# Deferring the first RMSNorm: raw tokens are transposed and projected, and the per-token factor is applied when projections leave PSUM; start-up order is rearranged to match

A Trainium2 kernel in Tile, reviewed for correctness before it was run.

## The reference

~~~python
import jax, jax.numpy as jnp
from jax import lax
import numpy as np
D_MODEL = 1024
BATCH = 1
SEQ = 256
DEPTH = 1
CHUNK = 64
QBLOCK = 128
SB_HEADS = 8
SB_HEAD_DIM = 64
SB_WIDTH = SB_HEADS * SB_HEAD_DIM
HG_HEADS = 8
HG_KDIM = 64
HG_VDIM = 64
HG_WIDTH = HG_HEADS * HG_KDIM
HG_VWIDTH = HG_HEADS * HG_VDIM
N_BRANCHES = 2
N_GROUPS = 4
EXPERTS_PER_GROUP = 4
N_EXPERTS = N_GROUPS * EXPERTS_PER_GROUP
TOP_K_INNER = 2
D_EXPERT = 512
IN_COLS = 3 * SB_WIDTH + 2 * HG_WIDTH + 2 * HG_VWIDTH + N_BRANCHES * D_MODEL
EPS = 1e-6
kernel_name = 'hybrid_stickbreak_hgrn2_hmoe'
def rmsnorm(x, g):
    xf = x.astype(jnp.float32)
    var = jnp.mean(xf * xf, axis=-1, keepdims=True)
    return (xf * lax.rsqrt(var + EPS) * g.astype(jnp.float32)).astype(x.dtype)
def stick_breaking_attention(q, k, v):
    b, h, s, dh = q.shape
    nb = s // QBLOCK
    scale = dh ** -0.5
    key_pos = jnp.arange(s)
    q_blocks = q.reshape(b, h, nb, QBLOCK, dh).transpose(2, 0, 1, 3, 4)
    def one_block(args):
        q_blk, blk = args
        z = jnp.einsum('bhqd,bhkd->bhqk', q_blk, k, preferred_element_type=jnp.float32) * scale
        q_pos = blk * QBLOCK + jnp.arange(QBLOCK)
        mask = key_pos[None, :] < q_pos[:, None]
        log_beta = jax.nn.log_sigmoid(z)
        log_keep = jnp.where(mask, jax.nn.log_sigmoid(-z), 0.0)
        later = jnp.concatenate([log_keep[..., 1:], jnp.zeros_like(log_keep[..., :1])], axis=-1)
        log_survive = lax.cumsum(later, axis=3, reverse=True)
        a = jnp.where(mask, jnp.exp(log_beta + log_survive), 0.0)
        return jnp.einsum('bhqk,bhkd->bhqd', a.astype(v.dtype), v)
    out = lax.map(one_block, (q_blocks, jnp.arange(nb)))
    return out.transpose(1, 2, 0, 3, 4).reshape(b, h, s, dh)
def hgrn2_chunk_scan(q, k, log_f, v):
    b, s, h, dk = q.shape
    dv = v.shape[-1]
    nc = s // CHUNK
    def to_chunks(t):
        return t.reshape(b, nc, CHUNK, h, t.shape[-1]).transpose(1, 0, 3, 2, 4)
    causal = jnp.tril(jnp.ones((CHUNK, CHUNK), dtype=bool))
    def step(state, xs):
        qc, kc, gc, vc = xs
        cum = jnp.cumsum(gc, axis=2)
        diff = cum[:, :, :, None, :] - cum[:, :, None, :, :]
        decay = jnp.exp(jnp.where(causal[:, :, None], diff, -jnp.inf))
        scores = jnp.einsum('bhtk,bhsk,bhtsk->bhts', qc, kc, decay)
        o = (jnp.einsum('bhts,bhsv->bhtv', scores, vc)
             + jnp.einsum('bhtk,bhkv->bhtv', qc * jnp.exp(cum), state))
        last = cum[:, :, -1, :]
        state = (state * jnp.exp(last)[..., None]
                 + jnp.einsum('bhsk,bhsv->bhkv', kc * jnp.exp(last[:, :, None, :] - cum), vc))
        return state, o
    init = jnp.zeros((b, h, dk, dv), jnp.float32)
    _, out = lax.scan(step, init, (to_chunks(q), to_chunks(k), to_chunks(log_f), to_chunks(v)))
    return out.transpose(1, 0, 3, 2, 4).reshape(b, s, h, dv)
def mixer_sublayer(x, ln1_g, w_in, w_branch_sb, w_branch_hg, hg_norm_g, lb, w_out):
    f32 = jnp.float32
    bsz, s, _ = x.shape
    h = rmsnorm(x, ln1_g)
    proj = h @ w_in
    widths = [SB_WIDTH] * 3 + [HG_WIDTH] * 2 + [HG_VWIDTH] * 2 + [D_MODEL]
    splits = np.cumsum(widths).tolist()
    q_sb, k_sb, v_sb, q_hg, f_hg, i_hg, g_hg, gate_sb, gate_hg = jnp.split(proj, splits, axis=-1)
    def sb_heads(t):
        return t.reshape(bsz, s, SB_HEADS, SB_HEAD_DIM).transpose(0, 2, 1, 3)
    y_sb = stick_breaking_attention(sb_heads(q_sb), sb_heads(k_sb), sb_heads(v_sb))
    y_sb = y_sb.transpose(0, 2, 1, 3).reshape(bsz, s, SB_WIDTH)
    f = lb + (1.0 - lb) * jax.nn.sigmoid(f_hg.astype(f32))
    def hg_heads(t):
        return t.reshape(bsz, s, HG_HEADS, -1)
    o = hgrn2_chunk_scan(hg_heads(jax.nn.silu(q_hg.astype(f32))), hg_heads(1.0 - f),
                         hg_heads(jnp.log(f)), hg_heads(i_hg.astype(f32)))
    o = o * lax.rsqrt(jnp.mean(o * o, axis=-1, keepdims=True) + EPS)
    o = o.reshape(bsz, s, HG_VWIDTH) * hg_norm_g.astype(f32) * jax.nn.silu(g_hg.astype(f32))
    y_hg = o.astype(x.dtype)
    merged = (jax.nn.sigmoid(gate_sb) * (y_sb @ w_branch_sb)
              + jax.nn.sigmoid(gate_hg) * (y_hg @ w_branch_hg))
    return x + merged @ w_out
def hier_moe(h, w_rg, b_rg, w_re, b_re, w_gate, w_up, w_down):
    f32 = jnp.float32
    bsz, s, d = h.shape
    t = h.reshape(-1, d)
    n = t.shape[0]
    g_logits = (t @ w_rg).astype(f32) + b_rg.astype(f32)
    p_group = jax.nn.softmax(g_logits, axis=-1)
    g_idx = jnp.argmax(g_logits, axis=-1)
    w_grp = jnp.take_along_axis(p_group, g_idx[:, None], axis=1)
    e_logits = ((t @ w_re).astype(f32) + b_re.astype(f32)).reshape(n, N_GROUPS, EXPERTS_PER_GROUP)
    in_group = jnp.take_along_axis(e_logits, g_idx[:, None, None], axis=1)[:, 0]
    top_v, top_i = lax.top_k(in_group, TOP_K_INNER)
    w_sel = jax.nn.softmax(top_v, axis=-1) * w_grp
    expert_ids = g_idx[:, None] * EXPERTS_PER_GROUP + top_i
    combine = jnp.sum(jax.nn.one_hot(expert_ids, N_EXPERTS, dtype=f32) * w_sel[..., None], axis=1)
    y = jnp.zeros((n, d), f32)
    for e in range(N_EXPERTS):
        a = jax.nn.silu(t @ w_gate[e]) * (t @ w_up[e])
        y = y + combine[:, e:e + 1] * (a @ w_down[e]).astype(f32)
    return y.astype(h.dtype).reshape(bsz, s, d)
def setup_inputs(seed: int = 0) -> dict:
    key = jax.random.key(seed)
    ks = jax.random.split(key, 17)
    f32 = jnp.float32
    def nrm(k, shape, scale):
        return jax.random.normal(k, shape, f32) * scale
    return {
        'x': nrm(ks[0], (BATCH, SEQ, D_MODEL), 1.0),
        'ln1_g': 1.0 + nrm(ks[1], (DEPTH, D_MODEL), 0.02),
        'w_in': nrm(ks[2], (DEPTH, D_MODEL, IN_COLS), D_MODEL ** -0.5),
        'w_branch_sb': nrm(ks[3], (DEPTH, SB_WIDTH, D_MODEL), SB_WIDTH ** -0.5),
        'w_branch_hg': nrm(ks[4], (DEPTH, HG_VWIDTH, D_MODEL), HG_VWIDTH ** -0.5),
        'hg_norm_g': 1.0 + nrm(ks[5], (DEPTH, HG_VWIDTH), 0.02),
        'hg_lb_logits': nrm(ks[6], (DEPTH + 1, HG_WIDTH), 0.1),
        'w_out': nrm(ks[7], (DEPTH, D_MODEL, D_MODEL), D_MODEL ** -0.5),
        'ln2_g': 1.0 + nrm(ks[8], (DEPTH, D_MODEL), 0.02),
        'w_router_group': nrm(ks[9], (DEPTH, D_MODEL, N_GROUPS), D_MODEL ** -0.5),
        'b_router_group': nrm(ks[10], (DEPTH, N_GROUPS), 0.01),
        'w_router_expert': nrm(ks[11], (DEPTH, D_MODEL, N_EXPERTS), D_MODEL ** -0.5),
        'b_router_expert': nrm(ks[12], (DEPTH, N_EXPERTS), 0.01),
        'w_exp_gate': nrm(ks[13], (DEPTH, N_EXPERTS, D_MODEL, D_EXPERT), D_MODEL ** -0.5),
        'w_exp_up': nrm(ks[14], (DEPTH, N_EXPERTS, D_MODEL, D_EXPERT), D_MODEL ** -0.5),
        'w_exp_down': nrm(ks[15], (DEPTH, N_EXPERTS, D_EXPERT, D_MODEL), D_EXPERT ** -0.5),
        'final_g': 1.0 + nrm(ks[16], (D_MODEL,), 0.02),
    }
def reference(x, ln1_g, w_in, w_branch_sb, w_branch_hg, hg_norm_g, hg_lb_logits, w_out, ln2_g,
              w_router_group, b_router_group, w_router_expert, b_router_expert,
              w_exp_gate, w_exp_up, w_exp_down, final_g):
    lb_all = jnp.cumsum(jax.nn.softmax(hg_lb_logits.astype(jnp.float32), axis=0), axis=0)
    for l in range(DEPTH):
        x = mixer_sublayer(x, ln1_g[l], w_in[l], w_branch_sb[l], w_branch_hg[l], hg_norm_g[l],
                           lb_all[l], w_out[l])
        x = x + hier_moe(rmsnorm(x, ln2_g[l]), w_router_group[l], b_router_group[l],
                         w_router_expert[l], b_router_expert[l],
                         w_exp_gate[l], w_exp_up[l], w_exp_down[l])
    return rmsnorm(x, final_g)
_drawn_inputs = setup_inputs
def setup_inputs(seed=0):
    import zlib
    import numpy as np
    out = dict(_drawn_inputs(seed))
    spreads = {}
    factors = {'hg_norm_g': 5.07,
     'hg_lb_logits': 3.515,
     'ln2_g': 3.441,
     'b_router_group': 5.835,
     'b_router_expert': 6.584,
     'final_g': 2.864}
    for name, (base, spread) in spreads.items():
        noise = np.random.default_rng([zlib.crc32(name.encode()), seed]).standard_normal(out[name].shape)
        drawn = base * np.exp(spread * noise) if base else spread * noise
        out[name] = __import__('jax').numpy.asarray(drawn.astype(out[name].dtype))
    for name, factor in factors.items():
        out[name] = (out[name] * factor).astype(out[name].dtype)
    return out
~~~

## The kernel before

This version passed the check below.

Parts that the change does not touch are left out, as marked.

~~~python
import contextlib
from contextlib import ExitStack
import concourse.bass as bass
import concourse.tile as tile
from concourse import mybir
from concourse.masks import make_identity
from concourse._compat import with_exitstack
F32 = mybir.dt.float32
F32R = mybir.dt.float32r
BF16 = mybir.dt.bfloat16
I32 = mybir.dt.int32
AF = mybir.ActivationFunctionType
ALU = mybir.AluOpType
AX = mybir.AxisListType
PSUM = bass.MemoryType.PSUM
P = 128
NTOK = 256
D = 1024
KT = D // P
NE = 16
DE = 512
CAP = 64
EPS = 1e-6
THRESH = CAP
@with_exitstack
def hybrid_kernel(ctx: ExitStack, tc: tile.TileContext, x, ln1_g, w_in, w_bsb, w_bhg, hg_norm_g,
                  hg_lb, w_out, ln2_g, w_rg, b_rg, w_re, b_re, w_gate, w_up, w_down, final_g, out):
    nc = tc.nc
    cp = ctx.enter_context(tc.tile_pool(name="cp", bufs=1))
    bp = ctx.enter_context(tc.tile_pool(name="bp", bufs=1, reuse_waits="tile"))
    ps = ctx.enter_context(tc.tile_pool(name="ps", bufs=1, space=PSUM, reuse_waits="tile"))
# ... lines 32 to 38 left out
    def nosync(ins, after):
        tc.add_manual_dep(ins, after.name, mybir.DependencyInfo(
            mybir.DependencyClass.NoSync, mybir.DependencyReason.DATA), reason="table order")
    def act_set(name):
        ld = nc.scalar.preload_act_table_set(name).ins
        for i in special + barrier:
            nosync(ld, i)
        special.clear()
        barrier[:] = [ld]
    def act(out_, in_, func, **kw):
        i = nc.scalar.activation(out_, in_, func, **kw)
        if func in (AF.Exp, AF.Ln, AF.Sigmoid, AF.Silu):
            for b in barrier:
                nosync(i.ins, b)
            special.append(i.ins)
        return i
    EXPLN, SIGM, SILU = "natural_log_exp_and_others", "sigmoid_and_others", "silu_and_others"
    ctx.enter_context(tc.manual_schedule(engines={mybir.EngineType.PE}))
    def blk(tag, shape, dt=F32, name=None):
        return bp.tile([P] + list(shape), dt, name=name or tag, tag=tag)
    act_set(EXPLN)
    x2 = blk("x", [2, D], name="x2")
    xv = x.rearrange("(t p) d -> p t d", p=P)
    for t in range(2):
        nc.sync.dma_start(x2[:, t], xv[:, t])
    rowt = blk("w0", [2, P], name="rowt")
    rowa, rows = rowt[0:8, 0], rowt[0:20, 1]
    nc.scalar.dma_start(rowa, ln1_g.rearrange("(k p) -> k p", p=P))
    nc.scalar.dma_start(rows[0:8], hg_lb.rearrange("r (k p) -> (r k) p", p=P))
    nc.scalar.dma_start(rows[8:12], hg_norm_g.rearrange("(k p) -> k p", p=P))
    nc.scalar.dma_start(rows[12:20], ln2_g.rearrange("(k p) -> k p", p=P))
    ident = cp.tile([P, P], F32, name="ident")
    make_identity(nc, ident)
    epst = cp.tile([P, 1], F32, name="epst")
    nc.vector.memset(epst, EPS)
    LV = [1, 2, 4, 8, 16, 32, 64]
    cst = blk("cst", [2048], name="cst")
    m02 = cst[:, 0:384]
    trineg, negone, bones = (cst[:, 384 + P * i:384 + P * (i + 1)] for i in range(3))
    tro = cp.tile([P, 2, P], F32R, name="tro")
    trir, oner = tro[:, 0], tro[:, 1]
    idr = trir
    bone2 = cst[:, 768:770]
    lmask = cst[:, 896:896 + 64 * len(LV)].rearrange("p (l n) -> p l n", n=64)
    nc.gpsimd.memset(m02, 1.0)
    for c0 in (0, 256):
# ... lines 85 to 87 left out
    nc.gpsimd.affine_select(trineg, trineg, [[-1, P]], ALU.is_ge, 0.0, base=0, channel_multiplier=1)
    nc.vector.memset(negone, -1.0)
    nc.vector.tensor_copy(oner, negone)
    nc.vector.tensor_copy(trir, trineg)
    nc.vector.memset(bones, 0.0)
# ... lines 93 to 104 left out
    iota1 = cp.tile([P, CAP], F32, name="iota1")
    nc.gpsimd.iota(iota1, [[1, CAP]], base=1, channel_multiplier=0,
                   allow_small_or_imprecise_dtypes=True)
    trib = cp.tile([P, P], BF16, name="trib")
    nc.gpsimd.memset(trib, 1.0)
    nc.gpsimd.affine_select(trib, trib, [[1, P]], ALU.is_gt, 0.0, base=0, channel_multiplier=-1)
    oneb = cp.tile([P, P], BF16, name="oneb")
    nc.vector.memset(oneb, 1.0)
    ltri = cp.tile([P, 4, 4], F32, name="ltri")
    nc.gpsimd.memset(ltri, 1.0)
    nc.gpsimd.affine_select(ltri, ltri, [[1, 4], [-1, 4]], ALU.is_gt, 0.0, base=0, channel_multiplier=0)
    def warm(n, tag):
        pw = ps.tile([P, P], F32, name="warm%d" % warm.n, tag=tag)
        warm.n += 1
        for i in range(n):
            nc.tensor.matmul(pw, ident, ident, start=True, stop=True)
    warm.n = 0
    warm(8, "A1")
    g1c = cp.tile([P, 8], F32, name="g1c")
    cols = cp.tile([P, 20], F32, name="cols")
    pcol = ps.tile([P, 32], F32, name="pcol", tag="D0")
    nc.tensor.transpose(pcol[:, 0:8], rowa, ident[:8, :8])
    marks = {"g1c": nc.vector.tensor_copy(g1c, pcol[:, 0:8]).ins}
    warm(5, "A1")
    def rms_scale(dst, ss, n, nm):
        v = cp.tile(list(ss.shape), F32, name="v_" + nm)
        y = cp.tile(list(ss.shape), F32, name="y_" + nm)
        act(y, ss, AF.Ln, bias=epst, scale=1.0 / n)
        nc.vector.tensor_scalar(v, ss, -0.5 / n, -0.5 * EPS, ALU.mult, ALU.add)
        act(y, y, AF.Exp, scale=-0.5)
        nc.vector.tensor_scalar(v, y, y, v, ALU.mult, ALU.mult)
        nc.vector.tensor_scalar(dst, v, 1.5, y, ALU.add, ALU.mult)
    ring = ["r%d" % i for i in range(3)]
    state = {"n": 0, "tags": list(ring)}
    def load(src, shape, tag=None, parts=1):
        tags = state["tags"]
        load.n += 1
        if tag is None:
            tag = tags[state["n"] % len(tags)]
            state["n"] += 1
        w = blk(tag, shape, name="wt%d" % load.n)
        if parts == 1:
            nc.sync.dma_start(w, src)
        return w
    load.n = 0
    def split(raw, shape, k, pieces=1, pool=()):
        split.n += 1
        h = blk("sh%d" % (split.n % 2), shape, F32R, name="h%s" % k)
        l = blk("sl%d" % (split.n % 2), shape, F32R, name="l%s" % k)
        n = shape[0] // pieces
        for i in range(pieces):
            sl = slice(i * n, i * n + n)
            if pieces == 4 and i >= 2:
                nc.vector.tensor_copy(h[:, sl], raw[:, sl])
            else:
                marks["split"] = act(h[:, sl], raw[:, sl], AF.Copy).ins
            low = (nc.gpsimd if i in pool else nc.vector).tensor_sub(l[:, sl], raw[:, sl], h[:, sl].bitcast(F32))
        marks["low"] = low.ins
        return h, l
    split.n = 0
    def mm3(dst, pairs):
        n = len(pairs)
        for i, ((ah, al), (bh, bl)) in enumerate(pairs):
            nc.tensor.matmul(dst, ah, bh, start=i == 0, stop=False)
            nc.tensor.matmul(dst, ah, bl, start=False, stop=False)
            nc.tensor.matmul(dst, al, bh, start=False, stop=i == n - 1)
    wv = w_in.rearrange("(k p) c -> p k c", p=P)
    COLS = [8, 9, 6, 7, 12, 13, 0, 2, 1, 3]
    WIDE = [4, 10, 14, 16, 18, 20]
    NCH = len(COLS)
    NUN = NCH + 2 * len(WIDE)
    chunks = {}
    def pre(n):
        if NCH <= n < NUN:
            c, kh = WIDE[(n - NCH) // 2], (n - NCH) % 2
            raw = load(wv[:, 4 * kh:4 * kh + 4, c * 256:c * 256 + 512], [4, 512])
            chunks[n] = split(raw, [4, 512], "p%d_%d" % (c, kh), pieces=2)
        elif n < NCH:
            c = COLS[n]
            raw = load(wv[:, :, c * 256:(c + 1) * 256], [KT, 256])
            chunks[n] = split(raw, [KT, 256], "p%d" % c, **({"pieces": 4, "pool": (0, 1, 3)} if n == 0 else {"pieces": 2}))
    hTH = blk("tH", [KT, NTOK], F32R, "hTH")
    hTL = blk("tL", [KT, NTOK], F32R, "hTL")
    xn = blk("m0", [2, D], name="xn")
    ss1 = cp.tile([P, 2], F32, name="ss1")
    marks["xn"] = marks["g1c"]
    for t in range(2):
        with tc.issue_after(marks["xn"]):
            act(xn[:, t], x2[:, t], AF.Square, accum_out=ss1[:, t:t + 1])
            rms_scale(ss1[:, t:t + 1], ss1[:, t:t + 1], D, "n1%d" % t)
            marks["xn"] = nc.vector.tensor_scalar_mul(xn[:, t], x2[:, t], ss1[:, t:t + 1]).ins
    with tc.issue_after(marks["xn"]):
        pre(0)
    pts = [ps.tile([P, 2, NTOK], F32, name="pt%d" % k2, tag=["B0", "B1", "C0", "C1"][k2]) for k2 in range(4)]
    for t in range(2):
        for k in range(KT):
            nc.tensor.transpose(pts[k // 2][:, k % 2, t * P:(t + 1) * P], xn[:, t, k * P:(k + 1) * P], ident)
    for k2 in range(4):
        for k in (2 * k2, 2 * k2 + 1):
            marks["hT"] = act(hTH[:, k], pts[k2][:, k % 2], AF.Copy, scale=g1c[:, k:k + 1]).ins
        for k in (2 * k2, 2 * k2 + 1):
            marks["hL"] = nc.vector.scalar_tensor_tensor(hTL[:, k], pts[k2][:, k % 2], g1c[:, k:k + 1],
                                                         hTH[:, k].bitcast(F32), ALU.mult, ALU.subtract).ins
    gsb = blk("gs", [2, D], name="gsb")
    ghg = blk("gh", [2, D], name="ghg")
    qkT = blk("m0", [2, 4, NTOK], name="qkT")
    vv = blk("m1", [2, 2, 512], name="vv")
    QZ = blk("m2", [4, 2, NTOK], name="QZ")
    kf = blk("m3", [2, 4, NTOK], name="kf")
    kS, fE = kf[:, 0], kf[:, 1]
    esg = blk("m4", [2, 4, NTOK], name="esg")
    sgt = esg[:, 1]
    qk0 = esg[:, 0]
    with tc.issue_after(marks["low"]):
        nc.gpsimd.memset(QZ, 0.0)
    qs = blk("m5", [4, NTOK], name="qs")
    ngc, g2c = cols[:, 8:12], cols[:, 12:20]
    lb = cp.tile([P, 4], F32, name="lb")
    oml = cp.tile([P, 4], F32, name="oml")
    def vectors():
        pcol = ps.tile([P, 32], F32, name="pcol2", tag="D0")
        nc.tensor.transpose(pcol[:, 0:20], rows, ident[:20, :20])
        nc.vector.tensor_copy(cols, pcol[:, 0:20])
        lbm = cp.tile([P, 4], F32, name="lbm")
        nc.vector.tensor_max(lbm, cols[:, 0:4], cols[:, 4:8])
        lbe = cp.tile([P, 2, 4], F32, name="lbe")
# ... lines 231 to 235 left out
        nc.vector.tensor_mul(lb, lbe[:, 0], lbm)
        nc.vector.tensor_scalar(oml, lb, -1.0, 1.0, ALU.mult, ALU.add)
        nc.vector.tensor_scalar_mul(ngc, ngc, -0.5)
    pps = {}
    def wide(n, t):
        g, kh = (n - NCH) // 2, (n - NCH) % 2
        wh, wl = chunks[n]
        if kh == 0:
            pps[g, t] = ps.tile([P, 512], F32, name="pv%d_%d" % (g, t), tag="A%d" % t)
        pp = pps[g, t]
        sl = slice(t * P, (t + 1) * P)
        for k in range(4):
            hh, hl = hTH[:, 4 * kh + k, sl], hTL[:, 4 * kh + k, sl]
            nc.tensor.matmul(pp, hh, wh[:, k], start=kh == k == 0, stop=False)
            nc.tensor.matmul(pp, hh, wl[:, k], start=False, stop=False)
            nc.tensor.matmul(pp, hl, wh[:, k], start=False, stop=kh == 1 and k == 3)
        return pp
    def half(n, m):
        wh, wl = chunks[n]
        if m == 0:
            pps[n] = ps.tile([P, 2, 256], F32, name="pp%d" % n, tag="A%d" % (n % 2))
        pp = pps[n]
        if n == 0:
            for i, (w, h) in enumerate(((wh, hTH), (wh, hTL), (wl, hTH))) if m == 0 else ():
                for k in range(KT):
                    for j in range(2):
                        nc.tensor.matmul(pp[:, j], w[:, k, j * P:j * P + P], h[:, k], start=i == k == j == 0,
                                         stop=i == 2 and k == KT - 1, skip_group_check=True)
            return pp
        sl = slice(m * P, (m + 1) * P)
        mm3(pp[:, m], [((wh[:, k, sl], wl[:, k, sl]), (hTH[:, k], hTL[:, k])) for k in range(KT)])
        return pp
    def ev_f(i, pp):
        sl = slice(2 * i, 2 * i + 2)
        act(fE[:, sl], pp, AF.Sigmoid)
        for j in range(2 * i, 2 * i + 2):
            nc.vector.tensor_scalar(fE[:, j], fE[:, j], oml[:, j:j + 1], lb[:, j:j + 1], ALU.mult, ALU.add)
        nc.vector.tensor_scalar(kS[:, sl], fE[:, sl], -1.0, 1.0, ALU.mult, ALU.add)
    def ev_q(i, pp):
        sl = slice(2 * i, 2 * i + 2)
        act(qs[:, sl], pp, AF.Sigmoid)
        nc.vector.tensor_mul(qs[:, sl], qs[:, sl], pp)
        nc.gpsimd.tensor_mul(qk0[:, sl], qs[:, sl], kS[:, sl])
        for h in range(2):
            r = slice(h * 64, h * 64 + 64)
            nc.vector.tensor_mul(QZ[r, sl, h], qs[r, sl], fE[r, sl])
    def ev_g(i, pp):
        sl = slice(2 * i, 2 * i + 2)
        act(sgt[:, sl], pp, AF.Sigmoid)
        for j in range(2):
            nc.vector.scalar_tensor_tensor(sgt[:, 2 * i + j], pp[:, j], ngc[:, 2 * i + j:2 * i + j + 1],
                                           sgt[:, 2 * i + j], ALU.mult, ALU.mult)
    at = blk("m6", [2, 8, P], name="at")
    m7 = blk("m7", [2, 1024], name="m7")
    ax = m7[:, 0].rearrange("p (h n) -> p h n", h=8)
    dg = cp.tile([P, 2, 8], F32, name="dg")
    E = {1: fE.rearrange("p a n -> p (a n)")}
    ebuf = m7[:, 1]
    def diag():
        pd = ps.tile([P, 2, 4, 2], F32, name="pd", tag="C0")
        for t in range(2):
            for hp in range(4):
                nc.tensor.matmul(pd[:, t, hp], qk0[:, hp, t * P:(t + 1) * P], bone2, start=True, stop=True)
        nc.vector.tensor_copy(dg, pd.rearrange("p t a b -> p t (a b)"))
        for t in range(2):
            nc.gpsimd.tensor_mul(at[:, t], ident[:, None, :].to_broadcast([P, 8, P]),
                                 dg[:, t, :, None].to_broadcast([P, 8, P]))
    def level(i):
        B = LV[i]
        n = 64 // B
        for t in range(2):
            pl = ps.tile([P, 4, 2, 64], F32, name="pl%d_%d" % (i, t), tag="C%d" % t)
            for hp in range(4):
                rv = QZ[:, hp, :, t * P:(t + 1) * P].rearrange("p h (n two b) -> p h n two b", two=2, b=B)
                nc.tensor.matmul(pl[:, hp], kS[:, hp, t * P:(t + 1) * P], rv[:, :, :, 1, :],
                                 start=True, stop=True)
            av = at[:, t].rearrange("p h (n two b) -> p h n two b", two=2, b=B)[:, :, :, 1, :]
            nc.vector.copy_predicated(
                av,
                lmask[:, i].bitcast(I32).rearrange("p (n b) -> p n b", b=B)[:, None].to_broadcast([P, 8, n, B]),
                pl.rearrange("p a h (n b) -> p (a h) n b", b=B))
        nb = 256 // B // 2
        ev = E[B].rearrange("p (n two) -> p n two", two=2)
        kv = kS.rearrange("p a (n two b) -> p (a n) two b", two=2, b=B)[:, :, 0, :]
        marks["pool"] = nc.gpsimd.tensor_mul(kv, kv, ev[:, :, 1:2].to_broadcast([P, 4 * nb, B])).ins
        for h in range(2):
            r = slice(h * 64, h * 64 + 64)
            qv = QZ[r, :, h].rearrange("p a (n two b) -> p a n two b", two=2, b=B)[:, :, :, 1, :]
            e4 = E[B][r].rearrange("p (a n two) -> p a n two", a=4, two=2)[:, :, :, 0:1]
            nc.gpsimd.tensor_mul(qv, qv, e4.to_broadcast([64, 4, nb, B]))
        if B < 64:
            sz = 4 * nb
            E[2 * B] = ebuf[:, 1024 - 2 * sz:1024 - sz]
            nc.gpsimd.tensor_mul(E[2 * B], ev[:, :, 0], ev[:, :, 1])
    def cross():
        for g in range(2):
            pl = ps.tile([P, 2, 2, P], F32, name="px%d" % g, tag="C%d" % g)
            for j in range(2):
                hp = 2 * g + j
                nc.tensor.matmul(pl[:, j], kS[:, hp, 0:P], QZ[:, hp, :, P:256], start=True, stop=True)
            nc.vector.tensor_copy(ax[:, 4 * g:4 * g + 4], pl.rearrange("p a h n -> p (a h) n"))
    yhgs = []
    ysb = blk("ys", [2, 4, NTOK], F32R, "ysb")
    osb = blk("m5", [2, 4, NTOK], name="osb")
    pos, pms = {}, {}
    def hg_o(g):
        po = pos[g] = ps.tile([P, 2, NTOK], F32, name="po%d" % g, tag="C%d" % g)
        for j in range(2):
            hp = 2 * g + j
            for vt, src, c0, st, en in ((0, lambda hd: at[:, 0, hd], 0, True, True),
                                        (1, lambda hd: at[:, 1, hd], P, True, False),
                                        (0, lambda hd: ax[:, hd], P, False, True)):
                for h in range(2):
                    hd = 2 * hp + h
                    nc.tensor.matmul(po[h * 64:h * 64 + 64, j, c0:c0 + P], vv[:, 1, vt, hd * 64:hd * 64 + 64],
                                     src(hd), start=st, stop=en)
        s = slice(2 * g, 2 * g + 2)
        act(osb[:, 0, s], po, AF.Copy)
        nc.gpsimd.tensor_mul(osb[:, 1, s], osb[:, 0, s], osb[:, 0, s])
    def hg_m(g):
        s = slice(2 * g, 2 * g + 2)
        pm = ps.tile([P, 2, NTOK], F32, name="pm%d" % g, tag="B%d" % g)
        nc.tensor.matmul(pm, bones, osb[:, 1, s], start=True, stop=True)
        if not yhgs:
            yhgs.append([blk(tg, [4, NTOK], F32R, "yhg" + tg) for tg in ("yha", "yhb")])
        yhg = yhgs[0]
        rs, o = osb[:, 1, s], osb[:, 0, s]
        act(rs, pm, AF.Ln, bias=epst)
        act(rs, rs, AF.Exp, scale=-0.5)
        nt = blk("w%d" % g, [2, NTOK], name="nt%d" % g)
        act(nt, rs, AF.Square)
        nc.vector.scalar_tensor_tensor(nt, pm, EPS, nt, ALU.add, ALU.mult)
        nc.vector.scalar_tensor_tensor(rs, nt, -3.0, rs, ALU.add, ALU.mult)
        nc.gpsimd.tensor_mul(o, o, rs)
        nc.gpsimd.tensor_mul(o, o, sgt[:, s])
    def hg_y(g):
        s = slice(2 * g, 2 * g + 2)
        yhg, o = yhgs[0], osb[:, 0, s]
        act(yhg[0][:, s], o, AF.Copy)
        marks["dve"] = nc.vector.tensor_sub(yhg[1][:, s], o, yhg[0][:, s].bitcast(F32)).ins
    wks, us, zs = {}, {}, {}
    def sb_z(hp):
        wk = wks[hp] = blk("w%d" % (hp % 2), [2, 2, 384], name="sbw%d" % hp)
        us[hp] = [blk("yh" + "ab"[h], [2, 384], F32R, name="sbu%d%d" % (hp, h)) for h in range(2)]
        for h in range(2):
            zs[hp, h] = ps.tile([P, 384], F32, name="z%d_%d" % (hp, h), tag="B%d" % h)
        for k0, q0, c0 in ((0, 0, 0), (P, P, 256)):
            for h in range(2):
                r = slice(h * 64, h * 64 + 64)
                nc.tensor.matmul(zs[hp, h][:, c0:c0 + 256 - q0], qkT[r, 1, hp, k0:k0 + P], qkT[r, 0, hp, q0:],
                                 start=k0 == 0, stop=False, skip_group_check=True)
        for h in range(2):
            u, z = wk[:, h, 0], zs[hp, h]
            uh, ul = us[hp][h][:, 0], us[hp][h][:, 1]
            act(u, z, AF.Abs)
            act(u, u, AF.Exp, scale=-1.0)
            act(u, u, AF.Ln, bias=1.0)
            nc.vector.scalar_tensor_tensor(u, z, 0.0, u, ALU.max, ALU.add)
            for c0 in (0, 256):
                nc.gpsimd.affine_select(u[:, c0:c0 + P], u[:, c0:c0 + P], [[1, P]], ALU.is_gt, 0.0,
                                        base=0, channel_multiplier=-1)
            act(uh, u, AF.Copy)
            nc.vector.tensor_sub(ul, u, uh.bitcast(F32))
    def sb_t(hp):
        for h in range(2):
            z = zs[hp, h]
            for i in range(2):
                u = us[hp][h][:, i]
                nc.tensor.matmul(z, trir, u, start=False, stop=False, skip_group_check=True)
                nc.tensor.matmul(z[:, 128:256], oner, u[:, 256:384], start=False, stop=i == 1,
                                 skip_group_check=True)
        for h in range(2):
            a, z = wks[hp][:, h, 1], zs[hp, h]
            act(a, z, AF.Exp)
            for c0 in (0, 256):
                nc.gpsimd.affine_select(a[:, c0:c0 + P], a[:, c0:c0 + P], [[1, P]], ALU.is_gt, 0.0,
                                        base=0, channel_multiplier=-1)
    def sb_av(hp):
        py = ps.tile([P, NTOK], F32, name="py%d" % hp, tag="D0")
        for kt, q0, c0, st in ((0, 0, 0, True), (1, P, 256, False)):
            for h in range(2):
                hd = 2 * hp + h
                nc.tensor.matmul(py[h * 64:h * 64 + 64, q0:256], vv[:, 0, kt, hd * 64:hd * 64 + 64],
                                 wks[hp][:, h, 1, c0:c0 + 256 - q0], start=st, stop=not st,
                                 skip_group_check=True)
        act(ysb[:, 0, hp], py, AF.Copy)
        nc.vector.tensor_sub(ysb[:, 1, hp], py, ysb[:, 0, hp].bitcast(F32))
    tasks = {(0, 0): [vectors], (4, 1): [diag], (5, 0): [lambda: level(0)], (6, 0): [lambda: level(1)], (7, 0): [lambda: level(2)],
             (8, 0): [lambda: sb_z(0)], (8, 1): [lambda: level(3)], (9, 0): [lambda: sb_t(0)],
             (9, 1): [lambda: level(4)], (10, 0): [lambda: sb_z(1)], (10, 1): [lambda: level(5)],
             (11, 0): [lambda: sb_t(1)], (11, 1): [lambda: level(6)],
             (12, 0): [lambda: sb_av(0), lambda: sb_av(1), lambda: sb_z(2)], (12, 1): [cross], (13, 0): [lambda: sb_t(2)],
             (13, 1): [lambda: sb_z(3)], (14, 0): [lambda: sb_av(2)], (14, 1): [lambda: sb_t(3)],
             (15, 0): [lambda: hg_o(0)], (15, 1): [lambda: sb_av(3), lambda: hg_o(1)],
             (16, 0): [lambda: hg_m(0)], (16, 1): [lambda: hg_m(1)],
             (17, 1): [lambda: hg_y(0)], (18, 1): [lambda: hg_y(1)]}
    SIG0 = 18
    for n in range(NUN):
        if n == 0:
            with tc.issue_after(marks["hT"]), tc.issue_after(marks["hL"]):
                pre(1)
        else:
            pre(n + 1)
        if n == 6:
            act_set(EXPLN)
        if n == SIG0:
            act_set(SIGM)
        if n >= SIG0:
            c, t = divmod(n - SIG0, 2)
            gq = gsb[:, t, 512 * c:512 * c + 512]
            act(gq, gq, AF.Sigmoid)
        for m in range(2):
            if n >= NCH:
                pp = wide(n, m)
                g, kh = (n - NCH) // 2, (n - NCH) % 2
                if kh == 0:
                    pass
                elif g < 2:
                    nc.vector.tensor_copy(vv[:, g, m], pp)
                else:
                    gt = gsb if g < 4 else ghg
                    act(gt[:, m, 512 * (g % 2):512 * (g % 2) + 512], pp, AF.Copy if n < SIG0 else AF.Sigmoid)
            else:
                pp = half(n, m)
            if m == 1 and n < NCH:
                i = n % 2
                if n == 0:
                    act_set(SIGM)
                if n < 2:
                    ev_f(i, pp)
                elif n < 4:
                    ev_q(i, pp)
                elif n < 6:
                    ev_g(i, pp)
                else:
                    sl = slice(2 * (n // 8), 2 * (n // 8) + 2)
                    if i == 0:
                        nc.vector.tensor_scalar_mul(qkT[:, 0, sl], pp, 0.125)
                    else:
                        act(qkT[:, 1, sl], pp, AF.Copy)
            for t in tasks.get((n, m), ()):
                with tc.issue_after(marks["split"]) if n > 16 else contextlib.nullcontext():
                    t()
    wr = cp.tile([P, KT, 20], F32, name="wr")
    br = cp.tile([P, 20], F32, name="br")
    with tc.issue_after(marks["pool"]):
        nc.gpsimd.dma_start(wr[:, :, 0:4], w_rg.rearrange("(k p) e -> p k e", p=P))
        nc.gpsimd.dma_start(wr[:, :, 4:20], w_re.rearrange("(k p) e -> p k e", p=P))
        nc.gpsimd.dma_start(br[:, 0:4], b_rg.unsqueeze(0).to_broadcast([P, 4]))
        nc.gpsimd.dma_start(br[:, 4:20], b_re.unsqueeze(0).to_broadcast([P, 16]))
    with tc.issue_after(marks["dve"]):
        nc.vector.tensor_tensor(wr, wr, g2c[:, :, None].to_broadcast([P, KT, 20]), ALU.mult)
    mH = blk("tH", [KT, NTOK], F32R, "mH")
    mL = blk("tL", [KT, NTOK], F32R, "mL")
    wbv = [w.rearrange("(k p) c -> p k c", p=P) for w in (w_bsb, w_bhg)]
    wov = w_out.rearrange("(k p) c -> p k c", p=P)
    post = {}
    V = nc.vector
    def pre2(n):
        if n < 4:
            raw = load(wbv[n // 2][:, :, (n % 2) * 512:(n % 2) * 512 + 512], [4, 512])
            post[n] = split(raw, [4, 512], "b%d" % n, pieces=2)
        elif n < 8:
            kh, c = divmod(n - 4, 2)
            if n == 4:
                state["tags"], state["n"] = ["m0", "m2", "m3", "m6"], 0
            raw = load(wov[:, 4 * kh:4 * kh + 4, c * 512:(c + 1) * 512], [4, 512])
            if n == 7:
                h = blk("ys", [4, 512], F32R, "ho3")
                l = [blk(tg, [2, 512], F32R, "lo3" + tg) for tg in ("yha", "yhb")]
                for i in range(2):
                    sl = slice(2 * i, 2 * i + 2)
                    act(h[:, sl], raw[:, sl], AF.Copy)
                    nc.gpsimd.tensor_sub(l[i], raw[:, sl], h[:, sl].bitcast(F32))
                post[n] = [h[:, k] for k in range(4)], [l[k // 2][:, k % 2] for k in range(4)]
            else:
                h, l = split(raw, [4, 512], "o%d" % (n - 4), pieces=2, pool=(1,) if n < 6 else ())
                post[n] = [h[:, k] for k in range(4)], [l[:, k] for k in range(4)]
    rtag = state["n"] + 4
    pre2(0)
    def project(n, t):
# ... lines 517 to 519 left out
        pb = ps.tile([P, 512], F32, name="pb%d_%d" % (n, t), tag="A%d" % t)
# ... lines 521 to 526 left out
    def merge(n, t, pb):
        b, c = divmod(n, 2)
        cs = slice(512 * c, 512 * c + 512)
        gt = (gsb, ghg)[b][:, t, cs]
        V.tensor_mul(gt, gt, pb)
        if b == 1:
            marks["mg"] = V.tensor_add(gt, gt, gsb[:, t, cs]).ins
    ptm = {}
    def m_tr(c, t):
        for k in range(4):
            if t == 0 and k % 2 == 0:
                ptm[c, k // 2] = ps.tile([P, 2, NTOK], F32, name="ptm%d%d" % (c, k // 2), tag="BC"[c] + str(k // 2))
            nc.tensor.transpose(ptm[c, k // 2][:, k % 2, t * P:t * P + P],
                                ghg[:, t, (4 * c + k) * P:(4 * c + k) * P + P], ident)
    def m_split(c):
        for k2 in range(2):
            s = slice(4 * c + 2 * k2, 4 * c + 2 * k2 + 2)
            marks["mH"] = act(mH[:, s], ptm[c, k2], AF.Copy).ins
            marks["mL"] = V.tensor_sub(mL[:, s], ptm[c, k2], mH[:, s].bitcast(F32)).ins
    for n in range(4):
        if n < 3:
            pre2(n + 1)
        for t in range(2):
            pb = project(n, t)
            if n == 2 and t == 1:
                pre2(4)
            with tc.issue_after(marks["split"]) if n == 2 else contextlib.nullcontext():
                merge(n, t, pb)
            if n == 3 and t == 0:
                m_tr(0, 0)
                m_tr(0, 1)
                m_split(0)
    nc.gpsimd.tensor_copy(idr, ident)
    plg = ps.tile([P, 2, 32], F32, name="plg", tag="D0")
    ss2 = cp.tile([P, 2, 4], F32, name="ss2")
    xta = cp.tile([P, 2, P], F32, name="xta")
    xH = blk("gs", [2, D], F32R, "xH")
    xL = blk("gh", [2, D], F32R, "xL")
    def small(name, shape, dt=F32):
        return cp.tile([P] + shape, dt, name=name)
    def o_tr(c, t):
        ptr = ps.tile([P, 2, P], F32, name="ptr%d%d" % (c, t), tag="D1")
        for j in range(2):
            nc.tensor.transpose(ptr[:, j], x2[:, t, c * 256 + j * P:c * 256 + j * P + P], ident)
        with tc.high_priority():
            V.tensor_copy(xta, ptr)
    def o_lg(c, t):
        for j in range(2):
            nc.tensor.matmul(plg[:, t, 0:20], xta[:, j], wr[:, 2 * c + j],
                             start=(c == 0 and j == 0 and t == 0), stop=(c == 3 and j == 1),
                             skip_group_check=True)
    def o_ev(i, t, c0, c1, pp):
        cs = slice(c0, c1)
        V.tensor_add(x2[:, t, cs], x2[:, t, cs], pp)
        act(xL[:, t, cs], x2[:, t, cs], AF.Square, accum_out=ss2[:, t, i:i + 1])
        act(xH[:, t, cs], x2[:, t, cs], AF.Copy)
        nc.gpsimd.tensor_sub(xL[:, t, cs], x2[:, t, cs], xH[:, t, cs].bitcast(F32))
    sc = small("sc2", [2])
    sb3 = small("sb3", [2, 4])
# ... lines 586 to 592 left out
    def onehot(q, t):
        V.tensor_tensor(Sr[:, t * 256:t * 256 + 256].rearrange("p (e c) -> p e c", e=4),
                        iota1[:, None, :].to_broadcast([P, 4, CAP]),
                        posm[:, t, 4 * q:4 * q + 4, None].to_broadcast([P, 4, CAP]), ALU.is_equal)
    def rms_last(dst, ss, b, eng=None):
        eng = eng or V
        y, w = b[:, 2:3], b[:, 3:4]
        act(y, ss, AF.Ln, bias=b[:, 0:1], scale=1.0 / D)
        eng.tensor_scalar(w, ss, -0.5 / D, b[:, 1:2], ALU.mult, ALU.add)
        last = act(y, y, AF.Exp, scale=-0.5).ins
        eng.tensor_scalar(w, y, y, w, ALU.mult, ALU.mult)
        eng.tensor_scalar(dst, w, 1.5, y, ALU.add, ALU.mult)
        return last
    def rms_first(b, ss):
        V.tensor_scalar(b[:, 0:1], ss, 1.0 / D, EPS, ALU.mult, ALU.add)
        V.tensor_scalar_mul(b[:, 1:2], b[:, 0:1], -0.5)
    def route_rms(t, i, ss):
# ... lines 610 to 612 left out
    def route_rank(t):
        l5, c, e = lg[:, t], cgt[:, t], ceq[:, t]
        V.scalar_tensor_tensor(l5.rearrange("p g e -> p (g e)"), plg[:, t, 0:20], sc[:, t:t + 1], br,
                               ALU.mult, ALU.add)
        li = l5[:, :, :, None].to_broadcast([P, 5, 4, 4])
        lj = l5[:, :, None, :].to_broadcast([P, 5, 4, 4])
        V.tensor_tensor(e, lj, li, ALU.is_equal)
        V.tensor_tensor(c, lj, li, ALU.is_gt)
        V.tensor_tensor(e, e, ltri[:, None].to_broadcast([P, 5, 4, 4]), ALU.mult)
        V.tensor_add(c, c, e)
        V.tensor_reduce(rank[:, t], c, AX.X, ALU.add)
        V.tensor_single_scalar(og[:, t], rank[:, t, 0], 0.0, ALU.is_equal)
        V.scalar_tensor_tensor(sel[:, t], rank[:, t, 1:5], 1.5, og[:, t, :, None].to_broadcast([P, 4, 4]),
                               ALU.is_lt, ALU.mult)
    def route_pos(t):
        if t == 0:
            prks.append(ps.tile([P, 3, NE], F32, name="prk", tag="C1"))
        prk = prks[0]
        if t == 0:
            nc.tensor.matmul(prk[:, 0], trib, self_[:, 0], start=True, stop=True)
        else:
            nc.tensor.matmul(prk[:, 1], oneb, self_[:, 0], start=True, stop=False)
            nc.tensor.matmul(prk[:, 1], trib, self_[:, 1], start=False, stop=True)
        V.scalar_tensor_tensor(posm[:, t], prk[:, t], 1.0, self_[:, t], ALU.add, ALU.mult)
# ... lines 637 to 645 left out
    def o_mm(n, t, ks=range(4)):
        kh, c = divmod(n - 4, 2)
        wh, wl = post[n]
        if kh == 0 and ks[0] == 0:
            pq[c, t] = ps.tile([P, 512], F32, name="pq%d%d" % (c, t), tag="AB"[c] + str(t))
# ... lines 651 to 691 left out
    pgs = [ps.tile([P, 2, 256], F32, name="pg0_%d" % k2, tag=["A0", "A1", "C0", "B0"][k2]) for k2 in range(4)]
# ... lines 693 to 733 left out
    NP = NE // 2
# ... lines 735 to 772 left out
    def gather(q):
# ... lines 774 to 777 left out
        for k2 in range(KT // 2):
            pg = pgs[k2] if q == 0 else ps.tile([P, 2, 256], F32, name="pg%d_%d" % (q, k2), tag=wtile())
# ... lines 780 to 794 left out
    def prep(p):
        pw = ps.tile([P, 512], F32, name="pw%d" % p, tag=wtile())
# ... lines 797 to 805 left out
    def gateup(p, nm, between=None):
        pt = ps.tile([P, DE], F32, name="p%s%d" % (nm, p), tag="A0" if nm == "g" else "A1")
# ... lines 808 to 815 left out
    def mid(p, pgt, put):
        act(abuf, pgt, AF.Silu, scale=cwall[:, p, 1:2])
        V.scalar_tensor_tensor(abuf, put, cwall[:, p, 1:2], abuf, ALU.mult, ALU.mult)
        pT = ps.tile([P, 4, P], F32, name="pT%d" % p, tag=wtile())
# ... lines 820 to 822 left out
    def down(p, c0, c1, between=None):
        pd = ps.tile([P, c1 - c0], F32, name="pd%d_%d" % (p, c0), tag=wtile())
# ... lines 825 to 855 left out
    def bcast_gain():
        for dh in range(2):
            ds = slice(dh * 512, dh * 512 + 512)
            pg = ps.tile([P, 512], F32, name="pgf%d" % dh, tag=wtile())
# ... lines 860 to 862 left out
    py = [ps.tile([P, 512], F32, name="py_%d" % i, tag=["B0", "B1", "C0", "C1"][i]) for i in range(4)]
# ... lines 864 to 934 left out
    with tc.If(over > THRESH):
# ... lines 936 to 943 left out
        for k in range(KT):
            pt = ps.tile([P, NTOK], F32, name="dpt%d" % k, tag="A%d" % (k % 2))
# ... lines 946 to 951 left out
        for e in range(NE):
# ... lines 953 to 957 left out
            for nm in "gu":
                for t in range(2):
                    pgu[nm, t] = ps.tile([P, DE], F32, name="d%s%d%d" % (nm, e, t),
# ... lines 961 to 969 left out
            for t in range(2):
                act(ad[:, t], pgu["g", t], AF.Silu)
                V.tensor_mul(ad[:, t], ad[:, t], pgu["u", t])
                pT = ps.tile([P, 4, P], F32, name="dT%d%d" % (e, t), tag="C%d" % t)
# ... lines 974 to 976 left out
            for dh in range(2):
                ds = slice(512 * dh, 512 * dh + 512)
                wdn = load(w_down[e].rearrange("(k p) d -> p k d", p=P)[:, :, ds], [4, 512])
                for t in range(2):
                    pd = ps.tile([P, 512], F32, name="dd%d%d%d" % (e, dh, t), tag="D%d" % t)
# ... lines 982 to 989 left out
_INS = ['x', 'ln1_g', 'w_in', 'w_branch_sb', 'w_branch_hg', 'hg_norm_g', 'hg_lb_logits', 'w_out', 'ln2_g',
        'w_router_group', 'b_router_group', 'w_router_expert', 'b_router_expert',
        'w_exp_gate', 'w_exp_up', 'w_exp_down', 'final_g']
_OUTS = [((1, 256, 1024), 'float32')]
def kernel(**inputs):
# ... lines 995 to 1001 left out
    for name in _INS:
        a = _np.ascontiguousarray(inputs[name])
        arrays[f"in_{name}_dram"] = a
        args.append(nc.dram_tensor(f"in_{name}_dram", a.shape, _mybir.dt.from_np(a.dtype), kind="ExternalInput").ap())
    for i, (shape, dtype) in enumerate(_OUTS):
        dt = _mybir.dt.from_np(_np.dtype(dtype))
        args.append(nc.dram_tensor(f"out_{i}_dram", shape, dt, kind="ExternalOutput").ap())
# ... lines 1009 to 1014 left out
~~~

## The change

The first input projection no longer waits for the RMSNorm statistics. Raw `x2` is transposed at once, scaled by `ln1_g` only, split into high and low parts and multiplied with `w_in`. The per-token factor is computed meanwhile and applied at evacuation, as a `[P,1]` scale where tokens lie on partitions and as a broadcast row `fac` where tokens lie on the free axis. The first weight chunk arrives in four DMAs and its split is rebalanced, so TensorE starts real work earlier in place of warm-up matmuls.

~~~diff
--- before.py
+++ after.py
@@ -55,16 +55,16 @@
     EXPLN, SIGM, SILU = "natural_log_exp_and_others", "sigmoid_and_others", "silu_and_others"
     ctx.enter_context(tc.manual_schedule(engines={mybir.EngineType.PE}))
     def blk(tag, shape, dt=F32, name=None):
         return bp.tile([P] + list(shape), dt, name=name or tag, tag=tag)
-    act_set(EXPLN)
     x2 = blk("x", [2, D], name="x2")
     xv = x.rearrange("(t p) d -> p t d", p=P)
     for t in range(2):
         nc.sync.dma_start(x2[:, t], xv[:, t])
     rowt = blk("w0", [2, P], name="rowt")
     rowa, rows = rowt[0:8, 0], rowt[0:20, 1]
     nc.scalar.dma_start(rowa, ln1_g.rearrange("(k p) -> k p", p=P))
+    act_set(EXPLN)
     nc.scalar.dma_start(rows[0:8], hg_lb.rearrange("r (k p) -> (r k) p", p=P))
     nc.scalar.dma_start(rows[8:12], hg_norm_g.rearrange("(k p) -> k p", p=P))
     nc.scalar.dma_start(rows[12:20], ln2_g.rearrange("(k p) -> k p", p=P))
     ident = cp.tile([P, P], F32, name="ident")
@@ -119,14 +119,19 @@
         for i in range(n):
             nc.tensor.matmul(pw, ident, ident, start=True, stop=True)
     warm.n = 0
     warm(8, "A1")
+    pts = [ps.tile([P, 2, NTOK], F32, name="pt%d" % k2, tag=["B0", "B1", "C0", "C1"][k2]) for k2 in range(4)]
+    def x_tr(t):
+        for k in range(KT):
+            nc.tensor.transpose(pts[k // 2][:, k % 2, t * P:(t + 1) * P], x2[:, t, k * P:(k + 1) * P], ident)
+    x_tr(0)
     g1c = cp.tile([P, 8], F32, name="g1c")
     cols = cp.tile([P, 20], F32, name="cols")
     pcol = ps.tile([P, 32], F32, name="pcol", tag="D0")
     nc.tensor.transpose(pcol[:, 0:8], rowa, ident[:8, :8])
     marks = {"g1c": nc.vector.tensor_copy(g1c, pcol[:, 0:8]).ins}
-    warm(5, "A1")
+    x_tr(1)
     def rms_scale(dst, ss, n, nm):
         v = cp.tile(list(ss.shape), F32, name="v_" + nm)
         y = cp.tile(list(ss.shape), F32, name="y_" + nm)
         act(y, ss, AF.Ln, bias=epst, scale=1.0 / n)
@@ -153,9 +158,9 @@
         l = blk("sl%d" % (split.n % 2), shape, F32R, name="l%s" % k)
         n = shape[0] // pieces
         for i in range(pieces):
             sl = slice(i * n, i * n + n)
-            if pieces == 4 and i >= 2:
+            if pieces == 4 and i < 2:
                 nc.vector.tensor_copy(h[:, sl], raw[:, sl])
             else:
                 marks["split"] = act(h[:, sl], raw[:, sl], AF.Copy).ins
             low = (nc.gpsimd if i in pool else nc.vector).tensor_sub(l[:, sl], raw[:, sl], h[:, sl].bitcast(F32))
@@ -180,32 +185,49 @@
             raw = load(wv[:, 4 * kh:4 * kh + 4, c * 256:c * 256 + 512], [4, 512])
             chunks[n] = split(raw, [4, 512], "p%d_%d" % (c, kh), pieces=2)
         elif n < NCH:
             c = COLS[n]
-            raw = load(wv[:, :, c * 256:(c + 1) * 256], [KT, 256])
+            raw = load(wv[:, :, c * 256:(c + 1) * 256], [KT, 256], parts=4 if n == 0 else 1)
+            for i in range(4 if n == 0 else 0):
+                nc.sync.dma_start(raw[:, 2 * i:2 * i + 2], wv[:, 2 * i:2 * i + 2, c * 256:(c + 1) * 256])
             chunks[n] = split(raw, [KT, 256], "p%d" % c, **({"pieces": 4, "pool": (0, 1, 3)} if n == 0 else {"pieces": 2}))
     hTH = blk("tH", [KT, NTOK], F32R, "hTH")
     hTL = blk("tL", [KT, NTOK], F32R, "hTL")
     xn = blk("m0", [2, D], name="xn")
     ss1 = cp.tile([P, 2], F32, name="ss1")
-    marks["xn"] = marks["g1c"]
-    for t in range(2):
-        with tc.issue_after(marks["xn"]):
-            act(xn[:, t], x2[:, t], AF.Square, accum_out=ss1[:, t:t + 1])
-            rms_scale(ss1[:, t:t + 1], ss1[:, t:t + 1], D, "n1%d" % t)
-            marks["xn"] = nc.vector.tensor_scalar_mul(xn[:, t], x2[:, t], ss1[:, t:t + 1]).ins
-    with tc.issue_after(marks["xn"]):
-        pre(0)
-    pts = [ps.tile([P, 2, NTOK], F32, name="pt%d" % k2, tag=["B0", "B1", "C0", "C1"][k2]) for k2 in range(4)]
-    for t in range(2):
-        for k in range(KT):
-            nc.tensor.transpose(pts[k // 2][:, k % 2, t * P:(t + 1) * P], xn[:, t, k * P:(k + 1) * P], ident)
-    for k2 in range(4):
+    fac = cst[:, 1344:1600]
+    def gain_h(k2):
         for k in (2 * k2, 2 * k2 + 1):
             marks["hT"] = act(hTH[:, k], pts[k2][:, k % 2], AF.Copy, scale=g1c[:, k:k + 1]).ins
+    def gain_l(k2):
         for k in (2 * k2, 2 * k2 + 1):
             marks["hL"] = nc.vector.scalar_tensor_tensor(hTL[:, k], pts[k2][:, k % 2], g1c[:, k:k + 1],
                                                          hTH[:, k].bitcast(F32), ALU.mult, ALU.subtract).ins
+    with tc.high_priority():
+        gain_h(0)
+        gain_h(1)
+    pre(0)
+    gain_l(0)
+    gain_h(2)
+    gain_l(1)
+    gain_h(3)
+    gain_l(2)
+    gain_l(3)
+    def factors():
+        with tc.issue_after(marks["hT"]):
+            for t in range(2):
+                act(xn[:, t], x2[:, t], AF.Square, accum_out=ss1[:, t:t + 1])
+            for t in range(2):
+                rms_scale(ss1[:, t:t + 1], ss1[:, t:t + 1], D, "n1%d" % t)
+    def spread():
+        pf = ps.tile([P, NTOK], F32, name="pf", tag="D1")
+        for t in range(2):
+            dt = xn[:, 0, t * P:t * P + P]
+            nc.vector.tensor_scalar(dt, ident, ss1[:, t:t + 1], -1.0, ALU.mult, ALU.mult)
+            nc.tensor.matmul(pf[:, t * P:t * P + P], negone, dt, start=True, stop=True)
+        nc.vector.tensor_copy(fac, pf)
+    factors()
+    facb = fac[:, None, :].to_broadcast([P, 2, NTOK])
     gsb = blk("gs", [2, D], name="gsb")
     ghg = blk("gh", [2, D], name="ghg")
     qkT = blk("m0", [2, 4, NTOK], name="qkT")
     vv = blk("m1", [2, 2, 512], name="vv")
@@ -266,25 +288,29 @@
         mm3(pp[:, m], [((wh[:, k, sl], wl[:, k, sl]), (hTH[:, k], hTL[:, k])) for k in range(KT)])
         return pp
     def ev_f(i, pp):
         sl = slice(2 * i, 2 * i + 2)
-        act(fE[:, sl], pp, AF.Sigmoid)
+        nc.vector.tensor_mul(fE[:, sl], pp, facb)
+        act(fE[:, sl], fE[:, sl], AF.Sigmoid)
         for j in range(2 * i, 2 * i + 2):
             nc.vector.tensor_scalar(fE[:, j], fE[:, j], oml[:, j:j + 1], lb[:, j:j + 1], ALU.mult, ALU.add)
         nc.vector.tensor_scalar(kS[:, sl], fE[:, sl], -1.0, 1.0, ALU.mult, ALU.add)
     def ev_q(i, pp):
         sl = slice(2 * i, 2 * i + 2)
-        act(qs[:, sl], pp, AF.Sigmoid)
-        nc.vector.tensor_mul(qs[:, sl], qs[:, sl], pp)
+        nc.vector.tensor_mul(qk0[:, sl], pp, facb)
+        act(qs[:, sl], qk0[:, sl], AF.Sigmoid)
+        nc.vector.tensor_mul(qs[:, sl], qs[:, sl], qk0[:, sl])
         nc.gpsimd.tensor_mul(qk0[:, sl], qs[:, sl], kS[:, sl])
         for h in range(2):
             r = slice(h * 64, h * 64 + 64)
             nc.vector.tensor_mul(QZ[r, sl, h], qs[r, sl], fE[r, sl])
     def ev_g(i, pp):
         sl = slice(2 * i, 2 * i + 2)
-        act(sgt[:, sl], pp, AF.Sigmoid)
+        gq = qs[:, sl]
+        nc.vector.tensor_mul(gq, pp, facb)
+        act(sgt[:, sl], gq, AF.Sigmoid)
         for j in range(2):
-            nc.vector.scalar_tensor_tensor(sgt[:, 2 * i + j], pp[:, j], ngc[:, 2 * i + j:2 * i + j + 1],
+            nc.vector.scalar_tensor_tensor(sgt[:, 2 * i + j], gq[:, j], ngc[:, 2 * i + j:2 * i + j + 1],
                                            sgt[:, 2 * i + j], ALU.mult, ALU.mult)
     at = blk("m6", [2, 8, P], name="at")
     m7 = blk("m7", [2, 1024], name="m7")
     ax = m7[:, 0].rearrange("p (h n) -> p h n", h=8)
@@ -419,9 +445,9 @@
                                  wks[hp][:, h, 1, c0:c0 + 256 - q0], start=st, stop=not st,
                                  skip_group_check=True)
         act(ysb[:, 0, hp], py, AF.Copy)
         nc.vector.tensor_sub(ysb[:, 1, hp], py, ysb[:, 0, hp].bitcast(F32))
-    tasks = {(0, 0): [vectors], (4, 1): [diag], (5, 0): [lambda: level(0)], (6, 0): [lambda: level(1)], (7, 0): [lambda: level(2)],
+    tasks = {(0, 0): [vectors], (1, 0): [spread, lambda: ev_f(0, pps[0])], (4, 1): [diag], (5, 0): [lambda: level(0)], (6, 0): [lambda: level(1)], (7, 0): [lambda: level(2)],
              (8, 0): [lambda: sb_z(0)], (8, 1): [lambda: level(3)], (9, 0): [lambda: sb_t(0)],
              (9, 1): [lambda: level(4)], (10, 0): [lambda: sb_z(1)], (10, 1): [lambda: level(5)],
              (11, 0): [lambda: sb_t(1)], (11, 1): [lambda: level(6)],
              (12, 0): [lambda: sb_av(0), lambda: sb_av(1), lambda: sb_z(2)], (12, 1): [cross], (13, 0): [lambda: sb_t(2)],
@@ -450,30 +476,32 @@
                 g, kh = (n - NCH) // 2, (n - NCH) % 2
                 if kh == 0:
                     pass
                 elif g < 2:
-                    nc.vector.tensor_copy(vv[:, g, m], pp)
+                    nc.vector.tensor_scalar_mul(vv[:, g, m], pp, ss1[:, m:m + 1])
                 else:
                     gt = gsb if g < 4 else ghg
-                    act(gt[:, m, 512 * (g % 2):512 * (g % 2) + 512], pp, AF.Copy if n < SIG0 else AF.Sigmoid)
+                    act(gt[:, m, 512 * (g % 2):512 * (g % 2) + 512], pp, AF.Copy if n < SIG0 else AF.Sigmoid,
+                        scale=ss1[:, m:m + 1])
             else:
                 pp = half(n, m)
             if m == 1 and n < NCH:
                 i = n % 2
                 if n == 0:
                     act_set(SIGM)
                 if n < 2:
-                    ev_f(i, pp)
+                    if n:
+                        ev_f(i, pp)
                 elif n < 4:
                     ev_q(i, pp)
                 elif n < 6:
                     ev_g(i, pp)
                 else:
                     sl = slice(2 * (n // 8), 2 * (n // 8) + 2)
                     if i == 0:
-                        nc.vector.tensor_scalar_mul(qkT[:, 0, sl], pp, 0.125)
+                        nc.vector.scalar_tensor_tensor(qkT[:, 0, sl], pp, 0.125, facb, ALU.mult, ALU.mult)
                     else:
-                        act(qkT[:, 1, sl], pp, AF.Copy)
+                        nc.vector.tensor_mul(qkT[:, 1, sl], pp, facb)
             for t in tasks.get((n, m), ()):
                 with tc.issue_after(marks["split"]) if n > 16 else contextlib.nullcontext():
                     t()
     wr = cp.tile([P, KT, 20], F32, name="wr")
~~~

## The check

The check is the build for the chip, then a run in the instruction-level simulator with its race detector on. The run must end, and the outputs must be finite and agree with the reference within bounds. The ways it can end:

A. it passes
B. a data race: two accesses to the same memory (SBUF, PSUM or DRAM) that nothing orders, a PSUM bank conflict among them
C. a semaphore race: a wait that different increments can meet, or an increment or clear that is not ordered with a wait and can change what the wait sees
D. deadlock or hang: instructions wait on each other for ever, whether the build finds the cycle, the simulator stops, or the run times out
E. NaN or inf turns up in an output or on the way
F. wrong values: finite, but they differ from the reference by more than the check allows
G. a read of memory that was never written or still holds another tile's data, or an access out of bounds
H. the build refuses the kernel: no space, an operand or instruction that the hardware rules do not allow, or a check of the builder such as low-precision accumulation
I. the chip stops the program with an error

## The review, before the run

**Algebra.** RMSNorm's factor is one scalar per token, so `(x*g*s) @ W = s*(x*g @ W)`. Every consumer of the first projection must apply `s` exactly once.
- `ev_f`, `ev_q` and `ev_g` multiply `pp` by `facb` before the sigmoid and use the scaled copy afterwards.
- The q rows use `pp * 0.125 * facb`, and the k rows use `pp * facb`.
- `vv` uses `ss1[:, m:m+1]`. In `wide(n, m)` the output partitions are tokens `m*128..`, so the index is right.
- Gates pass `scale=ss1[:, m:m+1]` to both Copy and Sigmoid. The later in-place sigmoid over `gsb` acts on values already scaled by the Copy.
- `hTH` and `hTL` have no other reader before tag `tH`/`tL` passes to `mH`/`mL`.

**Broadcast factor.** `dt` is `ident * ss1 * -1`, and `negone` is all -1. So `pf[m, n] = (-1)(-ss1[n]) = ss1[n]` on all partitions, in fp32 with one non-zero term. The second `start=True` in that bank clears bits but not data, and the first half is already complete.

**`fac` storage.** `lmask` ends at 896 + 64*7 = 1344, and `fac` is 1344:1600 of a 2048-wide tile. It overlaps no named view. It is written in `spread` before any `facb` read in code order, because task (1,0) lists `spread` first and `ev_f(0, pps[0])` second.

**Slot m0.** This deserves the least trust. `qkT = blk("m0", ...)` is requested before `spread` writes `xn`, also m0, with one buffer. The slot is taken at first write, and `qkT` is first written at n=6, while `xn` is last read by the `pf` matmuls at n=1. The passing version has the same shape in m5: `osb` is requested before the loop that writes and reads `qs`.

**PSUM.** `pts` keep B0, B1, C0, C1, one 2 KiB bank each. `pcol` stays in D0 and `pf` takes D1, which has no earlier user in the visible code. All transposes are traced before the gain reads, so the ACT and DVE reads of a bank are ordered as before.

`pps[0]` in A0 now lives until task (1,0). The next A0 owner is n=2.

**Cycles.** TensorE follows code order: half(0), `vectors`, half(1,0), `pf`, half(1,1), half(2).
- half(2) waits for `ev_f(0)` to read A0. That needs `fac`, which needs `pf`, which is already issued.
- half(1) needs chunk 1's split, which is independent of `fac`.
- Chunk 2's split reuses `sh1`/`sl1` and waits only for half(0).
- The edges from `marks["hT"]`, `marks["hL"]` and `marks["low"]` all point to earlier instructions.

**Activation tables.** The Ln/Exp of `factors` and those of `vectors` are traced before `act_set(SIGM)` at (0,1). That load is placed after everything in `special`. `ev_f(0)` is traced after it and is held by `barrier`. Moving the first `act_set(EXPLN)` past one DMA issue changes nothing for its users.

**Scratch reuse.**
- `ev_q` holds scaled q in `qk0` until ACT and DVE have read it, and GpSimd then overwrites it. These are tracked dependencies.
- `ev_g` reuses `qs` at n=4 and 5. Its earlier readers are the `ev_q` products, and `diag` and `level` do not use `qs`. `osb` takes m5 only at n=15.

**Loads and split.** `parts=4` suppresses the DMA inside `load`, and four DMAs of two k-slices fill all KT=8. The DVE copy for `i < 2` and the ACT copy otherwise cover all four pieces. `marks["split"]` and `marks["low"]` are still set, and the last `low` is still on GpSimd.

**Operands.** Each new DVE instruction has at most one PSUM tensor. Zero-stride broadcast inputs and Copy with a pointer scale already appear in the passing kernel.

**Numerics.** `ss1` is accumulated from the squares of `x2` and turned into the factor in place as before. Raw x is about unit scale, so the two-part F32R split has the same relative error. Moving one multiplication costs an ulp or so.

The unseen lines that build `cst` are the remaining doubt, along with the m0 order.

A 86%, B 2%, C 1%, D 4%, E 1%, F 3%, G 2%, H 1%, I 0%.

Forecast: A

## The result

The version passed the check.

## An earlier try

An earlier version of this change read memory that it had not written, or went out of bounds:

~~~text
RuntimeError: Attempt to read data for sbuf tensor cst_82 (id: 10) accessed memory that's uninitialized
~~~

From that version to this one:

~~~diff
--- before.py
+++ after.py
@@ -440,19 +440,19 @@
         py = ps.tile([P, NTOK], F32, name="py%d" % hp, tag="D0")
         for kt, q0, c0, st in ((0, 0, 0, True), (1, P, 256, False)):
             for h in range(2):
                 hd = 2 * hp + h
                 nc.tensor.matmul(py[h * 64:h * 64 + 64, q0:256], vv[:, 0, kt, hd * 64:hd * 64 + 64],
                                  wks[hp][:, h, 1, c0:c0 + 256 - q0], start=st, stop=not st,
                                  skip_group_check=True)
         act(ysb[:, 0, hp], py, AF.Copy)
         nc.vector.tensor_sub(ysb[:, 1, hp], py, ysb[:, 0, hp].bitcast(F32))
-    tasks = {(0, 0): [vectors], (1, 0): [spread], (4, 1): [diag], (5, 0): [lambda: level(0)], (6, 0): [lambda: level(1)], (7, 0): [lambda: level(2)],
+    tasks = {(0, 0): [vectors], (1, 0): [spread, lambda: ev_f(0, pps[0])], (4, 1): [diag], (5, 0): [lambda: level(0)], (6, 0): [lambda: level(1)], (7, 0): [lambda: level(2)],
              (8, 0): [lambda: sb_z(0)], (8, 1): [lambda: level(3)], (9, 0): [lambda: sb_t(0)],
              (9, 1): [lambda: level(4)], (10, 0): [lambda: sb_z(1)], (10, 1): [lambda: level(5)],
              (11, 0): [lambda: sb_t(1)], (11, 1): [lambda: level(6)],
              (12, 0): [lambda: sb_av(0), lambda: sb_av(1), lambda: sb_z(2)], (12, 1): [cross], (13, 0): [lambda: sb_t(2)],
              (13, 1): [lambda: sb_z(3)], (14, 0): [lambda: sb_av(2)], (14, 1): [lambda: sb_t(3)],
              (15, 0): [lambda: hg_o(0)], (15, 1): [lambda: sb_av(3), lambda: hg_o(1)],
              (16, 0): [lambda: hg_m(0)], (16, 1): [lambda: hg_m(1)],
              (17, 1): [lambda: hg_y(0)], (18, 1): [lambda: hg_y(1)]}
     SIG0 = 18
@@ -483,19 +483,20 @@
                     act(gt[:, m, 512 * (g % 2):512 * (g % 2) + 512], pp, AF.Copy if n < SIG0 else AF.Sigmoid,
                         scale=ss1[:, m:m + 1])
             else:
                 pp = half(n, m)
             if m == 1 and n < NCH:
                 i = n % 2
                 if n == 0:
                     act_set(SIGM)
                 if n < 2:
-                    ev_f(i, pp)
+                    if n:
+                        ev_f(i, pp)
                 elif n < 4:
                     ev_q(i, pp)
                 elif n < 6:
                     ev_g(i, pp)
                 else:
                     sl = slice(2 * (n // 8), 2 * (n // 8) + 2)
                     if i == 0:
                         nc.vector.scalar_tensor_tensor(qkT[:, 0, sl], pp, 0.125, facb, ALU.mult, ALU.mult)
                     else:
~~~

## Which parts matter

Each of these was run through the same check:

- the change without its part at lines 59 to 67 (from `act_set(EXPLN)`) of the kernel before: passed the check

## Why

The algebra is simple: RMSNorm's factor is one number per token, so it may be applied after the projection. What can go wrong is the moment and the place at which it is applied.

**`fac` must be written before it is read in code order.** This is the one place the evidence decides.
- Dependencies follow the order in which the code issues accesses. A read issued before its write has nothing to wait for.
- The earlier try kept `tasks` entry `(1, 0): [spread]` and called `ev_f(i, pp)` for n=0 at the end of that trip. `spread` runs only at n=1, after `half(1, 0)`.
- So `nc.vector.tensor_mul(fE[:, sl], pp, facb)` was issued before `nc.vector.tensor_copy(fac, pf)`. The simulator reported a read of uninitialised memory in `cst_82`, the tensor that holds `fac`.
- The passing version has `(1, 0): [spread, lambda: ev_f(0, pps[0])]`, and `if n:` removes the early call. These are the only two differences between the tries.

**`fac` lies in free space.** `lmask` ends at 896 + 64·7 = 1344 and `fac = cst[:, 1344:1600]` begins there. The error also indicates that the left-out lines building `cst` had not filled that range. A start a few columns below 1344 would have overwritten part of the last mask, which could give wrong values (not run).

**Bank A0 is held longer.** `pps[0]` now stays alive until `ev_f(0)` in trip n=1, and n=2 takes A0 again.
- TensorE runs in code order: `half(0)`, `half(1, 0)`, the `pf` matmuls, `half(1, 1)`, `half(2, 0)`. The matmuls that `ev_f(0)` needs are ahead of the instruction that waits for its release.
- With `spread` and `ev_f(0)` moved to `(2, 0)`, `half(2, 0)` would come first in code order and `pf` after it. `half(2, 0)` would wait for A0, held until `ev_f(0)`, which needs `pf`, queued behind `half(2, 0)` on the same engine. That would be a deadlock (not run). In addition, `ev_f(1)`, still in trip n=1, would read `fac` before its write.

**Slot m0.** `qkT` is requested before `spread` writes `xn`, with one buffer. A slot goes to a tile at its first write. `qkT` is first written in trip n=6, and `xn` is last read by the `pf` matmuls in trip n=1. A write to `qkT` placed before `spread` would have to wait until `xn` is released, after the `pf` matmuls; whether such an order still builds was not run.

**The factor is applied once, on the right axis.** Projections with tokens on the free axis use `facb`. `wide` puts tokens on partitions and uses `ss1[:, m:m + 1]`. A fixed index such as `ss1[:, 0:1]` would have scaled the second token block wrongly without any error (not run).

**`pf` itself.** Each output sums one non-zero term, (-1)·(-ss1). Its two matmuls share a bank, both with `start=True`. The second touches other columns, and the Trainium skill's PSUM page states that a first matmul clears status bits, not data.

**Activation tables.** The Ln and Exp of `factors` are issued before `act_set(SIGM)`, which is placed after everything in `special`. `ev_f(0)` is issued after that load and ordered behind it by `barrier`.

The run with the part at lines 59 to 67 left out also passed, so moving `act_set(EXPLN)` is not needed to pass this check. The runs do not show the error margin, nor any gain in time. No run shown leaves out any other single part.

## On a chip

The Trainium skill's page on ScalarE states that a function missing from the active table set does not fault but writes a wrong, smooth-looking result. The change moves the first RMSNorm's Ln and Exp nearer the EXPLN-to-SIGM switch, and nothing shown says whether the simulator models which set is active. The code orders the switch through `special` and `barrier`; a chip run would test the accuracy of the tabled Ln, Exp and Sigmoid.

## The review in hindsight

The forecast was right. The deciding step was that `fac` "is written in `spread` before any `facb` read in code order, because task (1,0) lists `spread` first and `ev_f(0, pps[0])` second". That is exactly the point on which the earlier try failed, and the review settled it from the code. It cited only the task list; the order also needs `if n:`, which drops the early call for n=0.

The A0 argument was also done properly. It listed TensorE's order and showed that `pf` is already issued when `half(2)` waits.

Two weights could have been better. Slot m0 was named as deserving the least trust, while the earlier try failed at the order of `spread` against the first `facb` read, and no run shown failed at m0. The numerics paragraph asserts that the F32R split keeps the same relative error and gives no figure. The outcome agrees, but no run isolates that point.

## What to carry to other kernels

When a scale factor is moved from before a matmul to its evacuation, list every consumer in the order the code issues it and check that the factor's write is issued before the first of them. The first trip of a loop is one place to look, as the earlier try showed. Then check which result buffer must live longer because its evacuation now waits, and whether everything that evacuation needs is ahead of the buffer's next user on the in-order engine.
